# A change to a kernel

A Trainium2 kernel in raw Bass for eight cores. Each change is traced through the code before it is run; then its result is given, and at the end why.

## The inputs

From the reference program:

~~~python
D_MODEL = 2048
BATCH = 1
SEQ = 512
DEPTH = 2
DEC_BATCH = 8
DEC_SEQ = 4
PAST_LEN = 2048
PAGE_SIZE = 128
D_MIX = D_MODEL
HEAD_DIM = 64
D_ATT = D_MIX // 2
N_HEADS = D_ATT // HEAD_DIM
N_KV_HEADS = 4
GROUP = N_HEADS // N_KV_HEADS
D_KV = N_KV_HEADS * HEAD_DIM
WINDOW = 128
ROPE_THETA = 10000.0
D_POOL = D_MIX // 4
POOL_WINDOWS = (2, 4, 8, 16)
N_POOL_GROUPS = len(POOL_WINDOWS)
POOL_GROUP_DIM = D_POOL // N_POOL_GROUPS
POOL_HIST = max(POOL_WINDOWS) - 1
D_SGU = D_MIX - D_ATT - D_POOL
CHUNK = 128
N_SGU_HEADS = 4
SGU_HEAD_DIM = D_SGU // N_SGU_HEADS
SPLIT_SIZES = (D_ATT, D_KV, D_KV, D_ATT, D_POOL, D_POOL, D_SGU, D_SGU, D_SGU)
D_IN = sum(SPLIT_SIZES)
EPS = 1e-6
kernel_name = "hymba_swa_pool_sgu_step"
_drawn_inputs = setup_inputs
def setup_inputs(seed: int = 0) -> dict:
    key = jax.random.key(seed)
    ks = jax.random.split(key, 16)
    nrm = jax.random.normal
    win = min(WINDOW, PAST_LEN)
    return {
        "x_prompt": nrm(ks[0], (BATCH, SEQ, D_MODEL), jnp.float32),
        "x_sample": nrm(ks[1], (DEC_BATCH, DEC_SEQ, D_MODEL), jnp.float32),
        "cache_k": nrm(ks[2], (DEPTH, DEC_BATCH, win, N_KV_HEADS, HEAD_DIM), jnp.float32),
        "cache_v": nrm(ks[3], (DEPTH, DEC_BATCH, win, N_KV_HEADS, HEAD_DIM), jnp.float32),
        "state_pool": nrm(ks[4], (DEPTH, DEC_BATCH, POOL_HIST, D_POOL), jnp.float32),
        "w_in": nrm(ks[5], (DEPTH, D_MODEL, D_IN), jnp.float32) * D_MODEL ** -0.5,
        "w_out": nrm(ks[6], (DEPTH, D_MIX, D_MODEL), jnp.float32) * D_MIX ** -0.5,
        "norm_pre": 1.0 + 0.1 * nrm(ks[7], (DEPTH, D_MODEL), jnp.float32),
        "norm_post": 1.0 + 0.1 * nrm(ks[8], (DEPTH, D_MODEL), jnp.float32),
        "attn_sinks": 0.5 * nrm(ks[9], (DEPTH, N_HEADS), jnp.float32),
        "pool_w": nrm(ks[10], (DEPTH, N_POOL_GROUPS, POOL_GROUP_DIM, POOL_GROUP_DIM), jnp.float32) * POOL_GROUP_DIM ** -0.5,
        "pool_scale": 1.0 + 0.1 * nrm(ks[11], (DEPTH, D_POOL), jnp.float32),
        "sgu_ln_g": 1.0 + 0.1 * nrm(ks[12], (DEPTH, D_SGU), jnp.float32),
        "sgu_ln_b": 0.02 * nrm(ks[13], (DEPTH, D_SGU), jnp.float32),
        "sgu_w": nrm(ks[14], (DEPTH, N_SGU_HEADS, CHUNK, CHUNK), jnp.float32) * CHUNK ** -0.5,
        "sgu_b": 1.0 + 0.1 * nrm(ks[15], (DEPTH, N_SGU_HEADS, CHUNK), jnp.float32),
    }
def setup_inputs(seed=0):
    import zlib
    import numpy as np
    out = dict(_drawn_inputs(seed))
    spreads = {}
    factors = {'attn_sinks': 6.083, 'sgu_ln_b': 2.77}
    for name, (base, spread) in spreads.items():
        noise = np.random.default_rng([zlib.crc32(name.encode()), seed]).standard_normal(out[name].shape)
        drawn = base * np.exp(spread * noise) if base else spread * noise
        out[name] = __import__('jax').numpy.asarray(drawn.astype(out[name].dtype))
    for name, factor in factors.items():
        out[name] = (out[name] * factor).astype(out[name].dtype)
    return out
~~~

## The kernel

This version passes the check below. Parts that the changes do not touch are left out, as marked.

~~~python
from contextlib import ExitStack
import numpy as np
import concourse.bass as bass
from concourse import mybir
F32 = mybir.dt.float32
F32R = mybir.dt.float32r
ALU = mybir.AluOpType
ACT = mybir.ActivationFunctionType
AX_X = mybir.AxisListType.X
P = 128
CORES = 8
D = 2048
KT = D // P
DEPTH = 2
SEQ = 512
CB = SEQ // CORES
WIN = 128
HB = WIN // CB
DT = 4
HD = 64
NH, NKV, GROUP = 16, 4, 4
# ... lines 22 to 30 left out
NCOL = SMP + DT
F = (WIN, 2 * WIN)
SLOTS = (HB + 1, 1)
JG = (0, HB)
NF = tuple(NCOL - f for f in F)
NFMAX = NF[0]
KEYS = WIN + CB
PADH = HIST + 1
EXT = tuple(PADH + s * CB + PADH + DT for s in SLOTS)
VS_LEAD, XB_LEAD = CB, PADH
NB = 56
KV0, VS0, Q0, XB0, U0, GB0, GC0, GA0, OUT0 = 0, 4, 8, 16, 20, 24, 28, 32, 40
COL = {VS0: 4096, Q0: 0, XB0: 2560, U0: 3584, GB0: 3072, GC0: 4608, GA0: 1536}
# ... lines 44 to 52 stand in the diff
A0, S0, SEXP_AT, SPT_AT, SPV_AT, PM0 = (16, 20), (16, 19), (18, 21), (23, 25), (24, 27), (24, 28)
WIN_AT, MASK_AT, BN_AT, STD_AT, LN_AT = ((19, 1), (21, 2)), ((24, 25, 26, 27), (7,)), ((10, 11, 13, 14), (9, 9)), (15, 10), ((23, 24, 25, 26), (11, 11))
TURN_LN, TURN_LNS = ((9, 13), (8, 8)), ((12, 13), (8, 12))
UNIT_EVERY, EXP_AT, DEN_AT, TURN_AT, VALUE_AT, OUT_AT = (1, 2), (0, 1), (0, 2), (1, 3), (2, 5), (2, 6)
GATES = 4
GAIN_AT = (OUT0 + 6, OUT0 + 10, OUT0 + 14, NB)
SILU_AT = OUT0 - 12
UNITS = tuple(NKV * s for s in SLOTS)
UBASE = (0, UNITS[0])
XCHUNKS = (0, 1, 2, 4, 6, 8, 10, 12, 14, KT)
SPLIT_AFTER = (0, 1, 3, 5, 7, 9, 11, 13)
WARM = (12, 5, 16)
ADDS = 2 * KT - 3
NMASK, NTAB, NATT, NPOOL, NSPA, NNORM, OUTS = 2, 4, 4, 3, 2, 2, (8, 4)
SINK_AT, VT_AT = (15, VS0), (VS0 + 2, VS0 + 1)
def grouped(l, n):
    return l == DEPTH - 1 and n >= Q0
def group(n):
    return (n - Q0) // 4
def done_at(l, n):
    if not grouped(l, n):
        return n
    return n - n % 4 + 4 if GA0 <= n < OUT0 else n + 4
def unit_at(l, m, after):
    u, rest = divmod(m - after[l] - A0[l], UNIT_EVERY[l])
    return u if rest == 0 and 0 <= u < UNITS[l] else None
EVAC, GATE, GATED, MIXS = ([{} for _ in range(DEPTH)] for _ in range(4))
for _l in range(DEPTH):
    for _n in range(VS0, NB):
        if grouped(_l, _n):
# ... lines 83 to 86 left out
            elif GB0 <= _n < OUT0 and _n % 4 == 0:
                for _k, _d in enumerate((GATE, GATED, MIXS)):
                    _d[_l].setdefault(_n + 4 + _k - (_k > 0 and _n == OUT0 - 4), []).append(_n if _k < 2 else _n - GB0)
            continue
# ... lines 91 to 100 left out
for _i, _at in enumerate(SPLITS):
    _slot = (_i if _at[0] == 0 else 2 * (_at[1] - Q0) + _at[2]) % HS[_at[0]]
# ... lines 103 to 106 left out
def side_plan(l):
    plan = {}
    def at(n, k, key):
        plan.setdefault((n, k), []).append(key)
    s = SLOTS[l]
    a0, s0 = A0[l], S0[l]
    at(*((VS0, 2), (KV0, 12))[l], ("xsum", 0))
    for i in range((s + HB + 1) // 2):
        at(VT_AT[l], 1, ("vt", i))
    for j in range(s):
        at(TURN_LN[l][0] + j, TURN_LN[l][1], ("ln", j))
    at(*TURN_LNS[l], ("lns", 0))
    for u in range(UNITS[l]):
        at(a0 + u * UNIT_EVERY[l], -1, ("sc", u))
        at(a0 + u * UNIT_EVERY[l], -1, ("sd", u))
        at(a0 + u * UNIT_EVERY[l] + TURN_AT[l], 8 if u else 13, ("tp", u))
        at(a0 + u * UNIT_EVERY[l] + VALUE_AT[l], 6 - 2 * l, ("pv", u))
    at(s0, 15, ("ss", 0))
    at(s0, 15, ("ss", 1))
    at(SPT_AT[l], 2, ("spt", 0))
    at(SPV_AT[l], 2, ("spv", 0))
    for g in range(4):
        at(*((PM0[0] + g, 10), (PM0[1] + g // 2, 2 + 8 * (g % 2)))[l], ("pm", g))
    for h in range(4 if l == 0 else 1):
        at(done_at(l, GC0 + h), 10, ("sg", h))
    if l < DEPTH - 1:
        at(NB - 1, KT, ("ysum", 0))
# ... lines 134 to 140 stand in the diff
        return F[l] - WIN
    if VS0 <= n < Q0:
        return F[l] - VS_LEAD
    if XB0 <= n < U0:
        return F[l] - XB_LEAD
    return F[l]
def dual(l, n):
    return l == 0 and n >= VS0 and 2 * (NCOL - first_col(l, n)) <= 512
def duals(n):
    return sum(dual(0, i) for i in range(n + 1))
def raw_slot(l, m):
    if l == 0:
        return m % RAW1
    return RAW_FIRST[m] if m < len(RAW_FIRST) else RAW_TURN[(m - len(RAW_FIRST)) % len(RAW_TURN)]
LANDS, BEFORE = {}, {}
_last, _uses = {}, {}
for _l in range(DEPTH):
    for _m in range(2 * NB):
        _slot = raw_slot(_l, _m)
        _at = (_l,) + divmod(_m, 2)
        LANDS[_at], BEFORE[_at] = (_slot, _uses.get(_slot, 0) + 1), _last.get(_slot)
        _last[_slot], _uses[_slot] = _at, _uses.get(_slot, 0) + 1
def side_bank(l, kind, i):
    return {"sc": 0, "sd": 1, "vt": i, "xt": i % 2, "ln": 3 - l, "tp": 2, "ss": 2 + i, "spt": 2, "spv": 3, "pm": (i + 1 - l) % 2, "sg": i % 2}.get(kind, 3)
# ... lines 165 to 173 left out
def program(nc, xt, w_units, cos_t, sin_t, mask_t, smask_t, inv_t, wmask_t, tri_t, ident_t, g_pre_t, g_post_t, g_row,
            kc, vc, kc_rows, vc_rows, state_t, sink_t, ssink_t, pool_w, pscale_t, ln_g, ln_b, wt_t, wts_t, bs_t,
            y_out, k_out, v_out, pool_out, vn_out, nk_s, nv_s):
    with ExitStack() as ctx:
        ctx.enter_context(nc.allow_non_contiguous_dma(reason="small parameters and the last columns of a few tiles"))
        def sb(name, shape, dt=F32):
            return ctx.enter_context(nc.sbuf_tensor(name, shape, dt))
        def sem(name):
            return ctx.enter_context(nc.semaphore(name))
        x = sb("x", [P, KT, NCOL])
        mix = sb("mix", [P, KT, NFMAX])
        w = [sb(f"w{j}", [P, HK, P])[:, :, :] for j in range(RAW1)]
        w_hi, w_lo = ([sb(f"{n}{j}", [P, HK, P], F32R) for j in range(HS[0])] for n in ("w_hi", "w_lo"))
        with ExitStack() as first:
            hs = first.enter_context(nc.sbuf_tensor("hs", [P, KT, 2, NCOL], F32R))
        h = sb("h", [P, KT, NFMAX])
        with ExitStack() as groups:
            h2 = groups.enter_context(nc.sbuf_tensor("h2", [P, KT, 2, XB_LEAD + NF[1]], F32R))
        x_tok = h[0:NF[1], :, :].rearrange("p t n -> p (t n)")[:, 0:D]
        g_tok = sb("g_tok", [P, 2 * KT * (XB_LEAD + NF[1])])[0:NF[1], 0:D]
        for parts, n in ((w_hi, "w_hi"), (w_lo, "w_lo")):
            parts += [sb(f"{n}{j}", [P, HK, P], F32R) for j in range(HS[0], HS[1])]
        sb("layer1_rest", [P, 2 * KT * NCOL - KT * NFMAX - 2 * KT * (XB_LEAD + NF[1]) - 2 * (HS[1] - HS[0]) * HK * P])
# ... lines 197 to 208 left out
        cv = sb("cv", [P, NKV * HD])
        sink, ssink = sb("sink", [P, NKV, 2]), sb("ssink", [NH, NKV])
        sink_h = sb("sink_h", [P, NKV, 2])
        poolw, pscale = sb("poolw", [P, 4, P]), sb("pscale", [P, 4])
        lnp = sb("lnp", [P, 2, FEAT])
        wt, wts = sb("wt", [P, 4, SLOTS[0], CB]), sb("wts", [DT, 4, DT])
        bs = sb("bs", [P, 4, NFMAX])
        vz, krot = sb("vz", [P, 2, NCOL]), sb("krot", [P, 2, NCOL])
        ksw = sb("ksw", [P, 2, NCOL])
        v_tok = sb("v_tok", [P, 2 * HB + 2, NKV * HD])
        with ExitStack() as late:
            mix_late = late.enter_context(nc.sbuf_tensor("mix_late", [P, HK, 2, NFMAX], F32R))
# ... lines 221 to 226 stand in the diff
        ps = sb("ps", [NH, NKV, WIN + DT])
        pst = sb("pst", [P, 2, NKV * NH])
        sms, ess = sb("sms", [NH, 6, NKV]), sb("ess", [NH, NKV])
        ext = [sb(f"ext{l}", [P, 4, EXT[l]]) for l in range(DEPTH)]
        win_a, win_b = sb("win_a", [P, EXT[0]]), sb("win_b", [P, EXT[0]])
        vsz = sb("vsz", [P, 4, VS_LEAD + NFMAX])
        vn = sb("vn", [P, 4, FEAT])
        stats, mv, rstd = sb("stats", [P, 4, 6]), sb("mv", [P, 4, 2]), sb("rstd", [P, 4])
        sgt = sb("sgt", [P, 2, NFMAX])
        sgt4 = sgt[:, :, :].rearrange("p a n -> p (a n)")[:, 0:4 * NF[1]].rearrange("p (a n) -> p a n", a=4)
        rms_tok = sb("rms_tok", [P, 2])
        zr = sb("zr", [P, GATES, NFMAX])
        zz = sb("zz", [P, 2, NFMAX + XB_LEAD])
        with ExitStack() as second:
            zt = second.enter_context(nc.sbuf_tensor("zt", [P, 4 * P], F32))
        zl = sb("zl", [P, 2, NFMAX + XB_LEAD])
        rpost = sb("rpost", [P, NFMAX])
        sq = sb("sq", [P, 2, NCOL])
        w += [x[:, t:t + HK, 0:P] for t in (0, HK)] + [vn[:, 1:3, :].rearrange("p j (t c) -> p (j t) c", c=P)]
        mix_flat = mix[:, :, :].rearrange("p t n -> p (t n)")
        mixes = [mix[:, :, :], mix_flat[:, 0:KT * NF[1]].rearrange("p (t n) -> p t n", n=NF[1])]
# ... lines 248 to 253 stand in the diff
        y_junk = sq[0:NF[1], :, :].rearrange("p e n -> p (e n)")[:, 0:4 * P]
        y_sums, y_inv = sb("y_sums", [P, 4]), sb("y_inv", [P, 3])
        Z = [ctx.enter_context(nc.psum_tensor(f"z{j}", [P, 512], F32)) for j in range(NZ)]
# ... lines 257 to 263 stand in the diff
        set_up, kv_used, half_used, z_ready, z_free, evac_done = (sem(n) for n in (
            "set_up", "kv_used", "half_used", "z_ready", "z_free", "evac_done"))
        k_swapped, q_swapped = sem("k_swapped"), sem("q_swapped")
        group_done, zt_ready, h2_hi_ready, h2_ready = sem("group_done"), sem("zt_ready"), sem("h2_hi_ready"), sem("h2_ready")
        lo_ready = sem("lo_ready")
        w_hi_ready, w_split, h_hi_ready, mix_hi_ready, mix_ready = (sem(n) for n in (
            "w_hi_ready", "w_split", "h_hi_ready", "mix_hi_ready", "mix_ready"))
        h_ready, sq_ready, acc_done, x_sum_done = sem("h_ready"), sem("sq_ready"), sem("acc_done"), sem("x_sum_done")
        yg_ready, upd_ready, x_ready, x_ready_v = sem("yg_ready"), sem("upd_ready"), sem("x_ready"), sem("x_ready_v")
        y_squared, y_total, y_rms, y_inv_ready, g_tok_in = (sem(n) for n in ("y_squared", "y_total", "y_rms", "y_inv_ready", "g_tok_in"))
        side_full = [sem(f"side_full{j}") for j in range(4)]
        side_free = [sem(f"side_free{j}") for j in range(4)]
        kv_raw, k_ready, kct_ready, k_halves = sem("kv_raw"), sem("k_ready"), sem("kct_ready"), sem("k_halves")
        max_ready, exp_ready, den_ready, norm_ready = (sem(n) for n in ("max_ready", "exp_ready", "den_ready", "norm_ready"))
        smax_ready, sexp_ready, sprob_ready = sem("smax_ready"), sem("sexp_ready"), sem("sprob_ready")
        wt_ready, pooled_ready = sem("wt_ready"), sem("pooled_ready")
        var_ready, std_ready, vn_ready = sem("var_ready"), sem("std_ready"), sem("vn_ready")
        rms_ready = sem("rms_ready")
        silu_ready, gate_done = sem("silu_ready"), sem("gate_done")
        own_v, y_scaled = sem("own_v"), sem("y_scaled")
        block = ctx.enter_context(nc.Block())
# ... lines 285 to 294 left out
        class Sides:
            def __init__(self, eng, l):
                self.eng, self.l = eng, l
            def bank(self, *key):
                return B[SIDE[(self.l,) + key][0]]
# ... lines 300 to 303 left out
            def wait_full(self, *key):
                b, turn = SIDE[(self.l,) + key]
                self.eng.wait_ge(side_full[b], turn + 1)
# ... lines 307 to 311 left out
            def freed(self, ins, *key):
                ins.then_inc(side_free[SIDE[(self.l,) + key][0]], 1)
        def gate_slot(l, n):
            return zr[:, n % GATES, 0:NF[l]]
        def gate_tile(n):
            return n - GA0 if n >= GA0 else n - GB0 + 8
# ... lines 318 to 324 left out
        def evacuations(l, n):
            if l and n >= Q0:
                return NB - 2 + Q0 - 1 + group(n)
# ... lines 328 to 339 left out
        def used(eng, l, n, hf):
            if n < VS0 and 2 * n + hf < 2 * VS0 - 1:
                eng.wait_ge(kv_used, l * (2 * VS0 - 1) + 2 * n + hf + 1)
            elif n < VS0:
                eng.wait_ge(z_ready, l * NB + VS0)
            elif (l, n, hf) in HALVES:
                eng.wait_ge(half_used, HALVES.index((l, n, hf)) + 1)
            elif grouped(l, n):
                eng.wait_ge(group_done, group(n) + 1)
            else:
                eng.wait_ge(z_ready, l * NB + n + 1)
        def low_ready(eng, at):
            eng.wait_ge(w_split, SPLITS.index(at) + 1)
        def mixed(l, i, part):
            if l:
                return mix2[:, i, part, :]
            if i < HK:
                return hs[:, 2 * i:2 * i + 2, part, 0:NFMAX // 2]
            return mix_late[:, i - HK, part, :]
# ... lines 359 to 362 left out
        def mixer(l, i):
            t = mixes[l][:, OUT_ORDER[i], 0:NF[l]]
            return t.rearrange("p (a n) -> p a n", a=2) if l == 0 and i < HK else t
# ... lines 366 to 378 left out
        def _(sp):
            def load_masks():
                for dst, src in ((mask[:, :, :], mask_t), (smask[:, :], smask_t)):
                    sp.dma_start(dst, src).then_inc(mask_in, 16)
            def load_tables():
                for dst, src in ((wmask[:, :, :], wmask_t), (tri[:, :], tri_t),
                                 (inv[:, :, :].rearrange("p g n -> p (g n)"), inv_t.rearrange("g n -> (g n)").partition_broadcast(P)),
                                 (g_post[:, :], g_post_t)):
                    sp.dma_start(dst, src).then_inc(tab_in, 16)
            def load_turn():
                sp.dma_start(cos[:, :], cos_t).then_inc(rot_in, 16)
                sp.dma_start(sin[:, :], sin_t).then_inc(rot_in, 16)
                sp.dma_start(ident[:, :], ident_t).then_inc(ident_in, 16)
            def load_attention(l):
                for dst, src in ((kct[:, :, 0:WIN], kc[l]), (cv[:, :], vc[l]), (sink[:, :, :], sink_t[l]), (ssink[:, :], ssink_t[l])):
                    sp.dma_start(dst, src).then_inc(att_in, 16)
            def load_pooling(l):
                c0 = EXT[l] - DT - HIST
                for dst, src in ((ext[l][:, :, c0:c0 + HIST], state_t[l]),
                                 (poolw[:, :, :], pool_w[l].rearrange("g c d -> c g d")), (pscale[:, :], pscale_t[l])):
                    sp.dma_start(dst, src).then_inc(pool_in, 16)
            def load_spatial(l):
                j = slice(JG[l], JG[l] + SLOTS[l])
                for dst, src in ((wt[:, :, j, :], wt_t[l][:, :, j, :]), (wts[:, :, :], wts_t[l])):
                    sp.dma_start(dst, src).then_inc(spatial_in, 16)
            def load_norm(l, i):
                sp.dma_start(lnp[:, i, :], (ln_g, ln_b)[i][l].partition_broadcast(P)).then_inc(norm_in, 16)
            def load_bias(l):
                c = slice(NFMAX - NF[l], NFMAX)
                sp.dma_start(bs[:, :, c], bs_t[l][:, c].partition_broadcast(P)).then_inc(bias_in, 16)
            def load_x(t0, t1, q):
                sp.dma_start(x[:, t0:t1, :], xt[:, t0:t1, :]).then_inc(x_in[q], 16)
            def load_half(l, n, hf):
                slot, _ = LANDS[(l, n, hf)]
                before = BEFORE[(l, n, hf)]
                if before in SPLITS:
                    low_ready(sp, before)
                elif before:
                    used(sp, *before)
                elif RAW2 - 2 <= slot < RAW2:
                    sp.wait_ge(x_ready, KT)
                src = w_units[l, n, :, hf * HK * P:(hf + 1) * HK * P].rearrange("p (t c) -> p t c", c=P)
                if (l, n, hf) == (0, 0, 0):
                    sp.dma_start(w[slot][:, 0:VS0, :], src[:, 0:VS0, :]).then_inc(w_first, 16)
                    load_x(XCHUNKS[1], XCHUNKS[2], 1)
                    sp.dma_start(w[slot][:, VS0:HK, :], src[:, VS0:HK, :]).then_inc(w_landed[slot], 16)
                    return
                sp.dma_start(w[slot], src).then_inc(w_landed[slot], 16)
            def write_keys(l):
                evacuated(sp, l, 1)
                evacuated(sp, l, 3)
                for dst, src in ((v_out[l], vz[:, :, NCOL - DT - WIN:NCOL]), (k_out[l], krot[:, :, NCOL - DT - WIN:NCOL])):
                    sp.dma_start(dst, src).then_inc(out_done, 16)
            def write_cache(l):
                for dst, src in ((nk_s[l], kc_rows[l, DT:WIN]), (nv_s[l], vc_rows[l, DT:WIN])):
                    sp.dma_start(dst, src).then_inc(out_done, 16)
            def values_read(key):
                b, turn = SIDE[(0,) + key]
                sp.wait_ge(side_free[b], turn + 1)
            def write_rows(l):
                evacuated(sp, l, U0 - 1)
                sp.wait_ge(vn_ready, sum(SLOTS[:l + 1]) + l + 1)
                sp.dma_start(pool_out[l], ext[l][:, :, EXT[l] - DT - PADH - HIST:EXT[l]]).then_inc(out_done, 16)
                sp.dma_start(vn_out[l], vn[0:DT, 3, :]).then_inc(out_done, 16)
            for l in range(DEPTH):
                late = (RAW1 + 1) // 2
                for n in range(NB):
# ... lines 446 to 466 left out
                        write_rows(0)
                    if l == 0 and n == GA0 - 1:
                        values_read(("spv", 0))
                        sp.wait_ge(max_ready, UNITS[0])
                        load_attention(1)
                    if l == 0 and n == GA0:
                        values_read(("pm", 3))
                        load_pooling(1)
                    if l == 0 and GA0 + 1 <= n <= GA0 + 2:
                        sp.wait_ge(vn_ready, SLOTS[0] + 1)
                        load_norm(1, n - GA0 - 1)
                    if l == 0 and n == GA0 + 4:
                        values_read(("sg", 3))
                        load_spatial(1)
                    if l == 0 and n == GA0 + 5:
                        load_bias(1)
                    if l == DEPTH - 1 and 2 * n == len(RAW_FIRST):
# ... lines 484 to 496 stand in the diff
                        load_half(l, n, hf)
            write_keys(DEPTH - 1)
            write_rows(DEPTH - 1)
            for i, q in ((0, 3), (1, 0), (3, 2)):
                sp.wait_ge(x_ready_v, i + 1)
                c = slice(q * 4 * P, (q + 1) * 4 * P)
                sp.dma_start(y_out[0:CB, c], x_tok[0:CB, c]).then_inc(y_done, 16)
            sp.wait_ge(y_done, 16 * 5)
            sp.wait_ge(out_done, 16 * sum(OUTS))
        @block.tensor
        def _(pe):
            pe.wait_ge(set_up, 2)
            for l in range(DEPTH):
# ... lines 510 to 517 left out
                def xsum(_):
# ... lines 519 to 522 left out
                    return pe.matmul(side.bank("xsum", 0)[:, kv0:NCOL], ones[:, :], acc[:, kv0:NCOL], start=True, stop=True)
                def x_turn(q):
                    pe.wait_ge(x_ready, (DEPTH - 1) * KT)
                    for j in range(4):
                        mm = turn(side.bank("xt", q)[0:nf, j * P:(j + 1) * P], x[:, 4 * q + j, f:NCOL])
                    return mm
                def ysum(_):
                    pe.wait_ge(acc_done, (l + 1) * ADDS)
                    pe.matmul(side.bank("ysum", 0)[:, 0:nf], ones[:, :], acc[:, 0:nf], start=True, stop=False)
# ... lines 532 to 534 left out
                    return pe.matmul(side.bank("ysum", 0)[:, 0:nf], ones[:, :], sq[:, (KT - 1) % 2, 0:nf], start=False, stop=True)
                def rms_turn(_):
                    pe.wait_ge(rms_ready, l + 1)
                    o = side.bank("rt", 0)
                    pe.matmul(o[0:nf, 0:1], rms[0:1, f:NCOL], ident[0:1, 0:1], start=True, stop=True)
                    return pe.matmul(o[0:nf + XB_LEAD, 1:2], rms[0:1, f - XB_LEAD:NCOL], ident[0:1, 0:1], start=True, stop=True)
                def v_turn(i):
# ... lines 542 to 544 left out
                    o = side.bank("vt", i)
                    for e in (2 * i, 2 * i + 1):
# ... lines 547 to 551 left out
                        else:
                            continue
# ... lines 554 to 556 left out
                def scores(u, e):
                    g, j = divmod(u, s)
                    p0 = e * HD
                    evacuated(pe, l, Q0 + 2 * g + 1)
# ... lines 561 to 563 left out
                    return pe.matmul(side.bank(("sc", "sd")[e], u)[:, 0:KEYS], q_rot[p0:p0 + HD, g, j, :, :].rearrange("p e q -> p (e q)"),
                                     keys[p0:p0 + HD, g // 2, kv0 + j * CB:kv0 + j * CB + KEYS], start=True, stop=True)
                def turn_probs(u):
                    pe.wait_ge(norm_ready, ub + u + 1)
                    o = side.bank("tp", u)
# ... lines 569 to 572 left out
                def values(u):
                    g, j = divmod(u, s)
# ... lines 575 to 577 left out
                    o = [side.bank("pv", u)[e * HD:(e + 1) * HD, 0:P] for e in range(2)]
                    for e in range(2):
                        pe.matmul(o[e], v_tok[:, j + e, c], pt[:, u % 2, 2 * e * P:(2 * e + 1) * P], start=True, stop=False)
                    pe.matmul(o[0], v_tok[0:CB, j + HB, c], pt[0:CB, u % 2, P:2 * P], start=False, stop=True)
                    return pe.matmul(o[1], v_tok[CB:P, (j - 1) % (s + HB), c], pt[CB:P, u % 2, P:2 * P], start=False, stop=True)
                def sample_scores(i):
# ... lines 584 to 586 left out
                    for t in range(2):
                        mm = pe.matmul(side.bank("ss", i)[0:NH, t * (WIN + DT):(t + 1) * (WIN + DT)],
                                       q_smp[i * HD:(i + 1) * HD, t, :, :].rearrange("p e t -> p (e t)"), kct[i * HD:(i + 1) * HD, t, :], start=True, stop=True)
                    return mm
                def sample_turn(_):
                    pe.wait_ge(sprob_ready, l + 1)
                    o = side.bank("spt", 0)
# ... lines 594 to 597 left out
                def sample_values(_):
                    side.wait_read("spt", 0)
                    e = s + HB
                    for g in range(NKV):
                        o = side.bank("spv", 0)[0:HD, g * NH:(g + 1) * NH]
                        pe.matmul(o, cv[:, g * HD:(g + 1) * HD], pst[:, 0, g * NH:(g + 1) * NH], start=True, stop=False)
                        mm = pe.matmul(o, v_tok[0:DT, e, g * HD:(g + 1) * HD], pst[0:DT, 1, g * NH:(g + 1) * NH],
                                       start=False, stop=True)
                    return mm
                def pool_mix(g):
                    pe.wait_ge(pooled_ready, l * 4 + g + 1)
                    pe.wait_ge(pool_in, 16 * NPOOL * (l + 1))
                    return pe.matmul(side.bank("pm", g)[:, 0:nf], poolw[:, g, :], mixes[l][:, 8 + g, 0:nf], start=True, stop=True)
                def ln_turn(j):
                    evacuated(pe, l, VS0 + 3)
                    for t in range(4):
                        mm = turn(side.bank("ln", j)[:, t * P:(t + 1) * P], vsz[:, t, j * CB:j * CB + P])
                    return mm
                def lns_turn(_):
                    for t in range(4):
                        mm = turn(side.bank("lns", 0)[0:DT, t * P:(t + 1) * P], vsz[:, t, VS_LEAD + nf - DT:VS_LEAD + nf])
                    return mm
                def spatial(hh):
                    pe.wait_ge(vn_ready, sum(SLOTS[:l + 1]) + l + 1)
                    pe.wait_ge(wt_ready, 5 * (l + 1))
                    for h4 in (hh,) if l == 0 else range(4):
                        o = side.bank("sg", hh)[:, (h4 - hh) * nf:(h4 - hh + 1) * nf]
# ... lines 625 to 628 left out
                jobs = {"xsum": xsum, "ysum": ysum, "xt": x_turn, "rt": rms_turn, "vt": v_turn, "sc": lambda u: scores(u, 0), "sd": lambda u: scores(u, 1), "tp": turn_probs, "pv": values, "ss": sample_scores,
# ... lines 630 to 634 left out
                def landed(n, hf):
                    if (l, n, hf) in SPLITS:
                        low_ready(pe, (l, n, hf))
                    else:
                        slot, use = LANDS[(l, n, hf)]
                        pe.wait_ge(w_landed[slot], 16 * use)
# ... lines 641 to 661 left out
                def group_turn(q):
                    n = Q0 + 4 * q
# ... lines 664 to 685 left out
                def mixers(i):
                    def rhs(part):
                        if part is not None:
                            return mixed(l, i, part)
                        return hs[:, 2 * i:2 * i + 2, :, 0:NFMAX // 2].rearrange("p a e n -> p e a n") if i < HK else mix_late[:, i - HK, :, :]
# ... lines 691 to 694 left out
                for k in range(KT):
                    (n, hf), kk = divmod(k // 2, 2), k % 2
# ... lines 697 to 711 left out
                for n in range(VS0, NB):
                    side_jobs(n, -1)
                    if grouped(l, n):
                        q = group(n)
                        if n == Q0:
# ... lines 717 to 721 left out
                        elif n % 4 == 0:
                            evacuated(pe, l, GA0 + 3 if n < OUT0 + 12 else OUT0 - 1)
# ... lines 724 to 727 left out
                        continue
# ... lines 729 to 731 left out
                    for i in range(KT):
                        if i % HK == 0:
                            landed(n, i // HK)
# ... lines 735 to 737 left out
                        mm = product(Z[n % NZ][:, 0:(NCOL - c0) * (2 if two else 1)], n, i, i % HK, i // HK,
                                     columns(i, c0) if n < OUT0 else mixers(i), two)
                        if i == HK - 1:
# ... lines 741 to 744 left out
        def _(act):
# ... lines 746 to 748 left out
            def split(l, n, hf):
# ... lines 750 to 753 left out
                if (l, n, hf) == (0, 0, 0):
                    act.wait_ge(w_first, 16)
                    c = VS0
                    act.activation(w_hi[0][:, 0:c, :], w[slot][:, 0:c, :], ACT.Copy).then_inc(hi_first, 1)
                act.wait_ge(w_landed[slot], 16 * use)
                if SHARER[(l, n, hf)]:
                    used(act, *SHARER[(l, n, hf)])
                act.activation(w_hi[WHERE[(l, n, hf)]][:, c:HK, :], w[slot][:, c:HK, :], ACT.Copy).then_inc(w_hi_ready, 1)
            def second_sum(l, n):
                if dual(l, n):
# ... lines 764 to 767 left out
                    act.activation(zl[:, n % 2, 0:c], Z[n % NZ][:, c:2 * c], ACT.Copy).then_inc(lo_ready, 1)
            def split_mixer(l, i):
                hi, _, src = split_tiles(l, i)
                act.wait_ge(gate_done, parts_done(l, i))
                act.activation(hi, src, ACT.Copy).then_inc(mix_hi_ready, 1)
            for l in range(DEPTH):
# ... lines 774 to 776 left out
                def root(key, dst, src):
                    side.wait_full(key, 0)
                    side.freed(act.activation(dst, src, ACT.Sqrt, bias=eps[:, 0:1]), key, 0)
                def probs_out(u):
                    side.wait_full("tp", u)
                    o = side.bank("tp", u)
                    side.freed(act.activation(pt[:, u % 2, :], o[:, 0:3 * P], ACT.Copy), "tp", u)
# ... lines 784 to 789 left out
                def normalise(u):
                    act.wait_ge(den_ready, ub + u + 1)
                    for hp in range(2):
                        ins = act.activation(prob[:, u % 2, hp, :], prob[:, u % 2, hp, :], ACT.Copy, scale=sm[:, u % 2, 5, hp:hp + 1])
                    ins.then_inc(norm_ready, 1)
                def swap_query(n):
                    act.wait_ge(z_free, duals(n))
                    for q in range(4):
                        a, b = q * 32, (q ^ 1) * 32
                        act.activation(zz[a:a + 32, 1, 0:nf], zz[b:b + 32, 0, 0:nf], ACT.Copy).then_inc(q_swapped, 1)
                def swap_key(t):
# ... lines 801 to 803 left out
                    for q in range(4):
                        a, b = q * 32, (q ^ 1) * 32
                        act.activation(ksw[a:a + 32, t, kv0:NCOL], krot[b:b + 32, t, kv0:NCOL], ACT.Copy).then_inc(k_swapped, 1)
                def swap_halves(t):
                    act.wait_ge(k_ready, 2 * l + t + 1)
                    for e in range(2):
                        a, b = e * HD, (1 - e) * HD
                        act.activation(ksw[a:a + HD, t, kv0:NCOL], krot[b:b + HD, t, kv0:NCOL], ACT.Copy).then_inc(k_halves, 1)
                def attended(u):
                    g, j = divmod(u, s)
                    side.wait_full("pv", u)
                    o = side.bank("pv", u)[:, 0:P].rearrange("p (i q) -> p i q", i=2)
                    side.freed(act.activation(mixes[l][:, 2 * g:2 * g + 2, j * CB:(j + 1) * CB], o, ACT.Copy), "pv", u)
                def v_out_token(i):
                    side.wait_full("vt", i)
                    o = side.bank("vt", i)
# ... lines 820 to 824 left out
                    for e, size in parts:
                        ins = act.activation(v_tok[0:size, e, :], o[0:size, (e % 2) * 256:(e % 2 + 1) * 256], ACT.Copy)
                        if e == 0:
                            act.activation(v_tok[CB:P, s + HB - 1, :], o[0:CB, 0:256], ACT.Copy)
                    side.freed(ins, "vt", i)
# ... lines 830 to 835 left out
                def sample_probs_out():
                    side.wait_full("spt", 0)
                    o = side.bank("spt", 0)
                    act.activation(pst[:, 0, :], o[:, 0:NKV * NH], ACT.Copy)
                    side.freed(act.activation(pst[0:DT, 1, :], o[0:DT, NKV * NH:2 * NKV * NH], ACT.Copy), "spt", 0)
                def sample_attended():
                    side.wait_full("spv", 0)
                    for e in range(2):
                        o = side.bank("spv", 0)[0:HD, 0:NKV * NH].rearrange("p (i e t) -> p i e t", e=2, t=DT)[:, :, e, :]
                        ins = act.activation(mixes[l][e * HD:(e + 1) * HD, 0:8, nf - DT:nf], o, ACT.Copy)
                    side.freed(ins, "spv", 0)
                def silu(n):
# ... lines 848 to 852 left out
                    if n > GB0:
                        act.wait_ge(gate_done, parts_done(l, n - GB0) - 1)
                    act.activation(zr[:, :, 0:nf], turned_group(n), ACT.Silu).then_inc(silu_ready, 1)
                for t in range(KT):
                    gain = g_pre[:, l * KT + t:l * KT + t + 1]
                    if l == 0:
                        if t == 0:
                            act.wait_ge(g_in, 16)
                        if t in XCHUNKS:
                            act.wait_ge(x_in[XCHUNKS.index(t)], 16)
                        act.activation(hs[:, t, 0, :], x[:, t, :], ACT.Copy, scale=gain).then_inc(h_hi_ready, 1)
                        if t in SPLIT_AFTER:
                            split(0, *divmod(SPLIT_AFTER.index(t), 2))
# ... lines 866 to 868 left out
                    else:
                        act.wait_ge(x_ready, (l - 1) * KT + t + 1)
                        act.activation(h[:, t, :], x[:, t, kv0:NCOL], ACT.Copy, scale=gain).then_inc(h_ready, 1)
# ... lines 872 to 874 left out
                if l == 0:
                    for m in range(len(SPLIT_AFTER), 2 * VS0 + 2):
                        split(l, *divmod(m, 2))
                else:
                    root("xsum", rms[:, kv0:NCOL], side.bank("xsum", 0)[:, kv0:NCOL])
                    act.wait_ge(h_ready, (l + 1) * KT)
                    for t in range(0, KT, 4):
                        act.activation(h2[:, t:t + 4, 0, :], h[:, t:t + 4, WIN - XB_LEAD:], ACT.Copy).then_inc(h2_hi_ready, 1)
                    act.wait_ge(out_done, 16 * OUTS[0] * l)
                for n in range(VS0):
                    act.wait_ge(z_ready, l * NB + n + 1)
                    dst = vz[:, n, kv0:NCOL] if n < 2 else krot[:, n - 2, kv0:NCOL]
                    act.activation(dst, Z[n][:, 0:NCOL - kv0], ACT.Copy).then_inc(kv_raw, 1)
                    if l == 0 and n == 1:
                        split(l, VS0 + 1, 0)
                if l == 0:
                    root("xsum", rms[:, kv0:NCOL], side.bank("xsum", 0)[:, kv0:NCOL])
                for m in range(VS0, STEPS[l]):
                    if l and m % 4 == 0 and Q0 < m <= OUT0:
                        q = group(m) - 1
                        act.wait_ge(group_done, q + 1)
                        if q:
                            act.wait_ge(z_ready, l * NB + Q0 + 4 * q)
                        c = NCOL - first_col(l, Q0 + 4 * q)
                        side.wait_read("rt", 0)
                        i = int(c > nf)
                        act.activation(zt[0:c, :], Z[q % 2][0:c, :], ACT.Copy, scale=rms_tok[0:c, i:i + 1]).then_inc(zt_ready, 1)
# ... lines 902 to 911 left out
                    if l == 0 and Q0 < m <= XB0:
# ... lines 913 to 915 left out
                    if l and m == VS0 + 3:
                        side.wait_full("rt", 0)
                        act.activation(rms_tok[0:nf, 0:1], side.bank("rt", 0)[0:nf, 0:1], ACT.Copy)
                        side.freed(act.activation(rms_tok[0:nf + XB_LEAD, 1:2], side.bank("rt", 0)[0:nf + XB_LEAD, 1:2], ACT.Copy), "rt", 0)
# ... lines 920 to 939 left out
                        normalise(u)
                    if l and v is not None:
                        probs_out(v)
                    if SEXP_AT[l] <= m < SEXP_AT[l] + 2:
                        sample_exps(m - SEXP_AT[l])
                    if m == VS0 + 3:
                        evacuated(act, l, 3)
                        act.activation(kct[:, :, WIN:WIN + DT], krot[:, :, SMP:NCOL], ACT.Copy).then_inc(kct_ready, 1)
                    if VS0 + 3 <= m < VS0 + 5:
                        swap_halves(m - VS0 - 3)
                    for g in range(4):
                        if m != PM0[l] + (g if l == 0 else g // 2):
                            continue
# ... lines 953 to 962 stand in the diff
                        side.freed(act.activation(vn[:, j, :], side.bank("ln", j)[:, :], ACT.Copy), "ln", j)
                    if m == TURN_LNS[l][0]:
                        side.wait_full("lns", 0)
                        side.freed(act.activation(vn[0:DT, 3, :], side.bank("lns", 0)[0:DT, :], ACT.Copy), "lns", 0)
                    if m == STD_AT[l]:
                        act.wait_ge(var_ready, l + 1)
                        act.activation(rstd[:, 0:s], mv[:, 0:s, 1], ACT.Sqrt, bias=eps[:, 0:1])
                        act.activation(rstd[0:DT, 3:4], mv[0:DT, 3:4, 1], ACT.Sqrt, bias=eps[0:DT, 0:1]).then_inc(std_ready, 1)
                    if m == done_at(l, OUT0) + 2:
                        act.activation(eps2[:, :], eps[:, :], ACT.Sqrt)
                    last = l == 0 and m == OUT0
                    for i in () if last else MIXS[l].get(m, ()):
                        split_mixer(l, i)
# ... lines 976 to 989 left out
                if l < DEPTH - 1:
                    root("ysum", rms[:, 0:nf], side.bank("ysum", 0)[:, 0:nf])
                else:
# ... lines 993 to 996 left out
                    act.activation(y_tok[2], y_tok[2], ACT.Copy, scale=y_inv[0:nf, 2:3]).then_inc(y_scaled, 1)
                    act.wait_ge(x_ready_v, 3)
                    act.dma_start(y_out[0:CB, 4 * P:8 * P], x_tok[0:CB, 4 * P:8 * P]).then_inc(y_done, 16)
                    act.wait_ge(x_ready_v, 4)
                    act.dma_start(y_out[CB:nf, :], x_tok[CB:nf, :]).then_inc(y_done, 16)
        @block.vector
        def _(dve):
            own = Own(dve, own_v)
            def split(l, n, hf):
                at = (l, n, hf)
                if at in SPLITS:
                    c = 0
                    if at == (0, 0, 0):
                        c = VS0
                        dve.wait_ge(hi_first, 1)
                        dve.tensor_tensor(w_lo[0][:, 0:c, :], w[LANDS[at][0]][:, 0:c, :], w_hi[0][:, 0:c, :].bitcast(F32), ALU.subtract).then_inc(lo_first, 1)
                    dve.wait_ge(w_hi_ready, SPLITS.index(at) + 1)
                    dve.tensor_tensor(w_lo[WHERE[at]][:, c:HK, :], w[LANDS[at][0]][:, c:HK, :], w_hi[WHERE[at]][:, c:HK, :].bitcast(F32), ALU.subtract
# ... lines 1015 to 1021 left out
            for l in range(DEPTH):
# ... lines 1023 to 1026 left out
                def evacuate(n):
# ... lines 1028 to 1036 left out
                    if dual(l, n):
# ... lines 1038 to 1041 left out
                        if Q0 <= n < XB0:
# ... lines 1043 to 1049 left out
                    elif n < Q0:
                        ins = scaled(vsz[:, n - VS0, 0:VS_LEAD + nf], c0, NCOL)
# ... lines 1052 to 1057 left out
                    elif l and n < U0:
                        lead = SMP - c0
                        dve.tensor_copy(ext[l][:, :, 0:lead], z[:, :, 0:lead])
                        ins = dve.tensor_copy(ext[l][:, :, EXT[l] - DT:EXT[l]], z[:, :, lead:nc_])
                    elif l:
                        ins = dve.tensor_copy(mixes[l][:, 12:16, :], z)
                    elif n < U0:
                        g = n - XB0
                        scaled(ext[l][:, g, 0:SMP - c0], c0, SMP)
                        ins = scaled(ext[l][:, g, EXT[l] - DT:EXT[l]], SMP, NCOL)
# ... lines 1068 to 1072 left out
                def query_sums(n):
                    own.settle()
                    t = n - Q0
                    a, b = (v[:, :, 0:CB].rearrange("p (g e) n -> p g e n", e=2) for v in turned_q)
                    dve.tensor_tensor(q_rot[:, t // 2:t // 2 + 2, 0, :, :], a, b, ALU.add)
                    for g in range(2):
                        for e in range(2):
                            a, b = (v[e * HD:(e + 1) * HD, 2 * g:2 * g + 2, CB:nf] for v in turned_q)
                            ins = dve.tensor_tensor(q_smp[g * HD:(g + 1) * HD, t // 4, e:GROUP:2, :], a, b, ALU.add)
                    ins.then_inc(evac_done, 1)
                def queries(n):
                    t = n - Q0
                    p0 = (t // 2 % 2) * HD
                    a, b = (zz[:, i, 0:nf - DT].rearrange("p (j q) -> p j q", j=s) for i in range(2))
                    dve.tensor_tensor(q_rot[:, t // 2, 0:s, t % 2, :], a, b, ALU.subtract)
                    for e in range(2):
                        hh = (t % 2) * 2 + e
                        a, b = (zz[e * HD:(e + 1) * HD, i, nf - DT:nf] for i in range(2))
                        ins = dve.tensor_tensor(q_smp[p0:p0 + HD, t // 4, hh, :], a, b, ALU.subtract)
                    return ins
                def turn_query(n):
                    dve.wait_ge(q_swapped, 4 * (n - Q0 + 1))
# ... lines 1095 to 1104 left out
                def windows(g):
# ... lines 1106 to 1111 left out
                    a, e = ext[l][:, g, :], EXT[l]
# ... lines 1113 to 1122 left out
                    for p0, p1, c0 in ((0, nf - DT, PADH), (nf - DT, nf, e - DT)):
                        ins = dve.tensor_tensor(mixes[l][:, 8 + g, p0:p1], mixes[l][:, 8 + g, p0:p1], a[:, c0:c0 + p1 - p0], ALU.subtract)
# ... lines 1125 to 1137 left out
                def maxima(u):
                    g, j = divmod(u, s)
                    c = sm[:, u % 2, :, :]
                    for e, key in enumerate(("sc", "sd")):
                        side.wait_full(key, u)
                        apart(dve)
                        side.freed(dve.tensor_tensor_reduce(prob[:, u % 2, e, :], side.bank(key, u)[:, 0:KEYS], mask[:, JG[l] + j, :],
# ... lines 1145 to 1156 left out
                def sample_read():
                    for i in range(2):
                        side.wait_full("ss", i)
                        side.freed(dve.tensor_tensor(ps[:, i:NKV:2, :],
                                                     side.bank("ss", i)[0:NH, 0:2 * (WIN + DT)].rearrange("p (e k) -> p e k", e=2),
# ... lines 1162 to 1179 left out
                def gate(n):
# ... lines 1181 to 1185 left out
                    elif n == GA0:
                        side.wait_read("pv", UNITS[l] - 1)
                        side.wait_read("spv", 0)
                    apart(dve)
                    if GC0 <= n < GA0:
                        hh = n - GC0
                        if l:
                            dve.wait_ge(bias_in, 16 * (l + 1))
                            side.wait_full("sg", 0)
                            side.freed(dve.tensor_tensor(sgt4, side.bank("sg", 0)[:, 0:4 * nf].rearrange("p (a n) -> p a n", a=4),
# ... lines 1196 to 1200 left out
                    dve.tensor_tensor(o, o, a, ALU.mult).then_inc(gate_done, 1)
                if l == 0:
                    for t in range(KT):
# ... lines 1204 to 1208 left out
                        if t in SPLIT_AFTER:
                            split(0, *divmod(SPLIT_AFTER.index(t), 2))
# ... lines 1211 to 1213 left out
                    for m in range(len(SPLIT_AFTER), 2 * VS0 + 3):
                        split(l, *divmod(m, 2))
                    dve.wait_ge(rot_in, 32)
                else:
# ... lines 1218 to 1232 left out
                    dve.wait_ge(out_done, 16 * OUTS[0] * l)
# ... lines 1234 to 1250 left out
                for m in range(VS0, STEPS[l]):
# ... lines 1252 to 1264 left out
                    if l == 0 and Q0 < m <= XB0:
# ... lines 1266 to 1280 left out
                    if m in MASK_AT[l]:
                        for hh in range(4) if l else (MASK_AT[l].index(m),):
# ... lines 1283 to 1322 left out
                    if l and m in (Q0 + 5, Q0 + 9):
                        query_sums(m - 5)
                    for n in EVAC[l].get(m, ()):
                        if GC0 <= n < GA0:
# ... lines 1327 to 1368 left out
        def _(pool):
            pool.memset(ones[:, :], 1.0 / D).then_inc(set_up, 1)
            pool.memset(eps[:, :], EPS).then_inc(set_up, 1)
            for l in range(DEPTH):
                pool.memset(ext[l][:, :, PADH + SLOTS[l] * CB:PADH + SLOTS[l] * CB + 1], 0.0).then_inc(set_up, 1)
# ... lines 1374 to 1418 left out
def lay_out_shared(a):
    w_in = a["w_in"].reshape(DEPTH, KT, P, -1)
    w_out = a["w_out"].reshape(DEPTH, KT, P, -1)[:, OUT_ORDER]
    units = []
# ... lines 1423 to 1432 left out
    units = np.stack(units, 1)
# ... lines 1434 to 1468 left out
~~~

## The check

Each version is built for the chip and then run in the instruction-level simulator with its race detector on. The run must end, and the outputs must be finite and agree with the reference within bounds. A version can fail by a data race, a semaphore race, a deadlock, NaN or inf, wrong values, a read of memory that it has not written, or a refusal by the build. The simulator fills memory that was never written with NaN and refuses most reads of bytes that still belong to an earlier tile.

## Change 1, to the kernel above

~~~diff
--- before.py
+++ after.py
@@ -44,9 +44,10 @@
 KV_COLS = (1280, 1408, 1024, 1152)
 OUT_ORDER = list(range(8, 16)) + list(range(0, 8))
 HK = KT // 2
-RAW1, RAW2, RAW3 = 5, 10, 15
-RAW_FIRST = (0, 1, 2, 3, 4, 5, 6, 7, 0, 1, 2, 3, 8, 9, 4, 5, 6, 7, 0, 1, 2, 3, 8, 9, 4, 7, 0, 1, 2, 3, 8, 9)
-RAW_TURN = (10, 11, 12, 13, 14, 4, 7, 0, 1, 2, 3, 8, 9)
+RAW1, RAW2, RAW3, RAW4 = 5, 10, 15, 19
+RAW_FIRST = (5, 6, 7, 15, 16, 17, 18, 2, 3, 4, 0, 1, 5, 6, 7, 17, 18, 8, 9, 2, 3, 4, 0, 1, 7, 18)
+RAW_TURN = (10, 11, 12, 13, 14, 8, 9, 2, 3, 4, 0, 1, 7)
+AHEAD = tuple(GA0 + 5 + 2 * i for i in range(7))
 HS = (3, 5)
 LEAD = (1, 2)
 NZ = 4
@@ -134,7 +135,7 @@
     else:
         at(VS0 + 2, 4, ("rt", 0))
         for q in range(4):
-            at(Q0 + q, 8, ("xt", q))
+            at(Q0 + q // 2, 8 * (q % 2), ("xt", q))
     return plan
 def first_col(l, n):
     if n < VS0:
@@ -221,6 +222,8 @@
         with ExitStack() as late:
             mix2 = late.enter_context(nc.sbuf_tensor("mix2", [P, KT, 2, NF[1]], F32R))
         q_rot, q_smp = sb("q_rot", [P, NKV, SLOTS[0], 2, CB]), sb("q_smp", [P, 2, GROUP, DT])
+        with ExitStack() as units:
+            w_units_raw = units.enter_context(nc.sbuf_tensor("w_units_raw", [P, HK * P], F32))
         prob = sb("prob", [P, 2, 2, KEYS])
         pt = sb("pt", [P, 2, 3 * P])
         sm, es = sb("sm", [P, 2, 6, 2]), sb("es", [P, 2, 2])
@@ -248,6 +251,9 @@
         w += [mix_flat[:, KT * NF[1] + i * HK * P:KT * NF[1] + (i + 1) * HK * P].rearrange("p (t c) -> p t c", c=P) for i in range(2)]
         x_flat = x[:, :, :].rearrange("p t n -> p (t n)")
         w += [x_flat[:, i * HK * P:(i + 1) * HK * P].rearrange("p (t c) -> p t c", c=P) for i in range(RAW3 - RAW2)]
+        spare = [v_tok[:, :, :].rearrange("p e n -> p (e n)"), vsz[:, :, :].rearrange("p t n -> p (t n)"),
+                 q_rot[:, :, :, :, :].rearrange("p g j e q -> p (g j e q)"), w_units_raw[:, :]]
+        w += [v[:, 0:HK * P].rearrange("p (t c) -> p t c", c=P) for v in spare]
         sq_flat = sq[:, :, :].rearrange("p e n -> p (e n)")
         turned_q = [sq[:, i, 0:4 * NF[1]].rearrange("p (a n) -> p a n", a=4) for i in range(2)]
         y_tok = [v_tok[0:NF[1], 2 * q:2 * q + 2, :].rearrange("p e n -> p (e n)") for q in range(3)] + [zt[0:NF[1], :]]
@@ -257,7 +263,7 @@
         B = [ctx.enter_context(nc.psum_tensor(f"side{j}", [P, 512], F32)) for j in range(4)]
         x_in = [sem(f"x_in{q}") for q in range(len(XCHUNKS) - 1)]
         w_first, hi_first, lo_first = sem("w_first"), sem("hi_first"), sem("lo_first")
-        w_landed = [sem(f"w_landed{j}") for j in range(RAW3)]
+        w_landed = [sem(f"w_landed{j}") for j in range(RAW4)]
         mask_in, tab_in, rot_in, ident_in, g_in, att_in, out_done, y_done = (sem(n) for n in (
             "mask_in", "tab_in", "rot_in", "ident_in", "g_in", "att_in", "out_done", "y_done"))
         pool_in, spatial_in, norm_in, bias_in = (sem(n) for n in ("pool_in", "spatial_in", "norm_in", "bias_in"))
@@ -484,13 +490,19 @@
                         for q in range(4):
                             b, turn = SIDE[(l, "xt", q)]
                             sp.wait_ge(side_full[b], turn + 1)
-                        low_ready(sp, (l,) + divmod(max(m for m, v in enumerate(RAW_FIRST) if v in (5, 6)), 2))
+                        used(sp, l, *divmod(max(m for m, v in enumerate(RAW_FIRST) if v in (5, 6)), 2))
                     if l == DEPTH - 1 and n == OUT0 + 8:
                         sp.wait_ge(group_done, group(OUT0))
                         for r0, r1 in ((0, CB), (CB, NF[1])):
                             sp.dma_start(g_tok[r0:r1, :], g_row.partition_broadcast(r1 - r0)).then_inc(g_tok_in, 16)
+                    if l == 0 and n == AHEAD[0]:
+                        values_read(("pv", UNITS[0] - 1))
+                    if l == 0 and n in AHEAD:
+                        load_half(DEPTH - 1, *divmod(AHEAD.index(n), 2))
                     for hf in range(2):
                         m = 2 * n + hf
+                        if l == DEPTH - 1 and m < len(AHEAD):
+                            continue
                         c = m + (m > 0)
                         if l == 0 and c + 1 < len(XCHUNKS):
                             load_x(XCHUNKS[c], XCHUNKS[c + 1], c)
@@ -953,10 +965,10 @@
                         act.wait_ge(pool_in, 16 * NPOOL * (l + 1))
                         side.wait_full("pm", g)
                         side.freed(act.activation(mixes[l][:, 8 + g, 0:nf], side.bank("pm", g)[:, 0:nf], ACT.Copy, scale=pscale[:, g:g + 1]), "pm", g)
-                    q = m - Q0
-                    if l == DEPTH - 1 and 0 <= q < 4:
-                        side.wait_full("xt", q)
-                        side.freed(act.activation(x_tok[:, q * 4 * P:(q + 1) * 4 * P], side.bank("xt", q)[0:nf, :], ACT.Copy), "xt", q)
+                    for q in range(4):
+                        if l == DEPTH - 1 and m == Q0 + q // 2:
+                            side.wait_full("xt", q)
+                            side.freed(act.activation(x_tok[:, q * 4 * P:(q + 1) * 4 * P], side.bank("xt", q)[0:nf, :], ACT.Copy), "xt", q)
                     j = m - TURN_LN[l][0]
                     if 0 <= j < s:
                         side.wait_full("ln", j)
~~~

### Trace

1. The diff, in order.
   - Constants: RAW4 = 19. RAW_FIRST shrinks to 26 entries and RAW_TURN is reordered. AHEAD is 37, 39, ..., 49, since GA0 = 32.
   - side_plan: the "xt" jobs move to Q0 + q // 2 at k = 0 or 8.
   - Allocation: `w_units_raw`, [P, 1024] F32, is opened after q_rot/q_smp and closed at once.
   - `w` gains slots 15 to 18: v_tok, vsz, q_rot, w_units_raw.
   - `w_landed` grows to 19 semaphores.
   - SP: `low_ready` becomes `used` at n = 13. A `values_read(("pv", 11))` stands at n = 37. Layer-1 halves 0 to 6 are loaded inside layer 0, and skipped later.
   - ACT: the xt copies follow the new times.

2. Shapes. The left-out lines set NCOL, but SLOTS = (3, 1) and F = (128, 256) fit NF = (196, 68) and NCOL = 324. Layer-1 halves 0..6 take slots 5, 6, 7, 15, 16, 17, 18. They load at layer-0 n = 37, 39, 41, 43, 45, 47, 49.

3. Slots 5 and 6 are x[:, 0:8, 0:128] and x[:, 8:16, 0:128]. Does layer 0 still need those columns at n = 37? They feed the hs split and the sums at the start of layer 0. Layer 1's own reads begin at kv0 = 128, and x_turn reads from column 256. The chain through pv 11 lies well after the hs split, so this closes.

4. Slot 7 is vn[:, 1:3, :]. Its last layer-0 reader is the spatial product, job "sg" at n = 28 to 31. SP waits `values_read(("sg", 3))` at n = GA0 + 4 = 36, ahead of the load at n = 41. Layer 1 writes only vn[:, 0] and vn[0:DT, 3]. No conflict.

5. Slot 15 is v_tok[:, 0:4, :], 1024 of 1536 floats. PE reads it in `values(u)`, the last at about n = 16 + 11 + 2 = 29. The wait for pv 11's side_free covers this. The sample read uses entry 5, which lies outside the slot. In layer 1, ACT writes v_tok after `side.wait_full("vt", i)`, and PE issues vt at n = 5, after the KV products that consume half 3. The Trainium skill's TensorE page states that matmuls complete in program order, so the write follows the reads.

6. Slot 16 is vsz: 4 × 260 = 1040 floats, enough for 1024. Layer-0 readers are ln_turn and lns_turn near n = 9 to 13, long past by n = 45. Layer 1's evacuations rewrite it from n = 4 on, after half 4 (n = 2) has been multiplied. That one holds too.

7. Slot 17 is q_rot, floats 0..1023. Under its own name it is last read by `scores` for u = 11 near n = 27, which pv 11 covers. But who else owns those bytes? The allocation reads:
   `mix_late = late.enter_context(nc.sbuf_tensor("mix_late", [P, HK, 2, NFMAX], F32R))` inside a `with ExitStack() as late:` that closes, then the same for mix2, and then `q_rot, q_smp = sb(...)`. Closing the stack returns the space, as it does for hs, whose region is refilled by h, g_tok (on h2's bytes), w_hi and w_lo 3 and 4, and `layer1_rest`, whose size is the remainder of hs. So mix_late starts where q_rot starts.
   Bytes: mix_late is 8 × 2 × 196 × 4 = 12544. q_rot is 6144, q_smp 128, prob 3072, pt 3072, totalling 12416; sm and es bring it to 12528. mix_late therefore spans q_rot, q_smp, prob, pt and a little more.

8. When is mix_late live? `mixed` returns `mix_late[:, i - HK, part, :]` for layer 0 and i ≥ 8. Those i come from gate tiles n = 32 to 39 (MIXS stores `_n - GB0`), and `gate` at `n == GA0` first waits on pv and spv, which fits an overlay that begins when attention ends. PE then uses `columns(i, c0) if n < OUT0 else mixers(i)`, with `for i in range(KT)`. So every output unit n = 40 to 55 of layer 0 reads all of mix_late.

9. Does SP wait for those reads before loading slot 17? At n = 47 it calls load_half(1, 2, 1). Layer 0 only uses slots m % 5, so `BEFORE[(1, 2, 1)]` is None, and slot 17 is not in 8..9, so `sp.wait_ge(x_ready, KT)` is skipped. The DMA starts with no wait of its own.
   What did SP wait for earlier? Half m of layer 0 waits for half m − 5. Before n = 47's own halves, SP has issued through m = 93, so it has waited for at most m = 88, the first half of n = 44. PE still has to read mix_late for units 45 to 55. The pv 11 wait refers to n = 29, before mix_late is even filled.

10. The overlap: slot 17's 1024 floats cover mix_late rows of 392 floats each, i = 8, 9 and most of 10. The DMA writes weights there while PE reads the split mixer values, with nothing ordering the two. The DMA page of the Trainium skill gives the completion semaphore as the ordering an author has, and here the DMA's issue is not behind any PE increment for units 45 to 55.

11. Slot 18: w_units_raw begins at byte 6144 + 128 = 6272 of the region, floats 1568 to 2591, which are mix_late i = 12 to 14. It loads at n = 49, with `BEFORE` None again. SP has then waited for halves to about m = 92, n = 46. Units 47 to 55 remain to be read, so the second overlap is of the same kind. In layer 1 the overlay with prob and pt would be in order: half 25 (n = 12) is split before scores start at n = 20.

12. Remaining places. The xt jobs use banks 0 and 1 in turn, and ACT copies at m = 8 and 9 match the PE times. x_tok lies over h, but PE's raw reads of h end at n = 7, before xt 0 in queue order. `used(sp, 1, 6, 1)` concerns a half that is not split, so the change from low_ready is coherent. SP's xt wait at n = 13 needs PE only to n = 9, whose weights are already requested. No deadlock appears at n = 37, since the pv 11 inputs do not depend on later loads.

13. Forecast. Two early loads write into storage that mix_late still occupies until layer 0's last output unit. The missing order does not depend on timing, and both transfers are issued on every schedule. Corrupted sums would follow as well, but the race detector should object first: DMA write against TensorE reads of the same SBUF bytes.

Verdict before the run: it fails with a data race (chance of passing: 4 in 100).

### Result

The version failed with a data race.

~~~text
RaceCondition: Single-core race (core 0)
WRITE(q_rot) without proper synchronization with prior op READ(mix_late) which is PE instruction #1711, but this WRITE is only synchronized with PE instructions through #1693. The current op is SDMA packets on HWDGE queue of SP (qSPDynamicHW) engines 0,1,2,3,4,5,6,7,8,9,10,11,12,13,14,15 (#150 on engine 0).
Prior Instruction I-2649 :  PE Matmult out=[dt.float32@z3_set:[[512, 128], [1, 196]]] in=[dt.float32r@mix_late_set:[[3136, 128], [1, 196]], dt.float32r@w_lo0_set:[[1024, 128], [1, 128]]] start_tensor_calc=False stop_tensor_calc=False tile_size=(128, 128) tile_position=(0, 0) 
Current Instruction I-302 :  SP DMACopy out=[dt.float32@q_rot_set:[[1536, 128], [1, 1024]]] in=[dt.float32@in_w_units_set+15205376:[[2048, 128], [1, 1024]]] queue=qSPDynamicHW mode=Copy oob_is_err=True cce_op=AluOpType.bypass single_packet=False ant_dge_precooked=True  update:S[w_landed17]+=16
~~~

## Trying a fix

Steps 9 and 10 found it: I-302, adding to `w_landed17`, fills slot 17 (`q_rot`); PE #1711 reads `mix_late`, with order only through #1693. Step 11 names slot 18's twin. Both need `z_ready` at `NB`, so both loads must leave layer 0's SP loop.

~~~diff
--- before.py
+++ after.py
@@ -48,5 +48,5 @@
 RAW_FIRST = (5, 6, 7, 15, 16, 17, 18, 2, 3, 4, 0, 1, 5, 6, 7, 17, 18, 8, 9, 2, 3, 4, 0, 1, 7, 18)
 RAW_TURN = (10, 11, 12, 13, 14, 8, 9, 2, 3, 4, 0, 1, 7)
-AHEAD = tuple(GA0 + 5 + 2 * i for i in range(7))
+AHEAD = tuple(GA0 + 5 + 2 * i for i in range(5))
 HS = (3, 5)
 LEAD = (1, 2)
@@ -422,4 +422,6 @@
                 elif before:
                     used(sp, *before)
+                elif slot >= RAW4 - 2:
+                    sp.wait_ge(z_ready, NB)
                 elif RAW2 - 2 <= slot < RAW2:
                     sp.wait_ge(x_ready, KT)
~~~

Five halves still load early. Halves 5 and 6 go out in layer 1, after all 56 layer-0 units have been multiplied, so no `mix_late` read remains. Every layer-0 weight load is issued before that wait, so it closes no cycle; later uses of slots 17 and 18 keep their own waits. The remaining risk is a second fault among the moved `xt` copies over `h`, whose ordering rests on left-out lines, or in slots 15 and 16. Chance of passing: 80 in 100.

The patched version passed the check.

The pass confirms that `z_ready` at `NB` orders slots 17 and 18 and closes no cycle; the forecast's doubt about the `xt` copies rested on left-out lines. It cures the fault, though it was not run on a chip, and gives up two of the seven early loads. Slot 18's wait was not tested alone. "both loads must leave layer 0's SP loop" is too strong: the end of its n = 55 pass, after both halves, precedes no layer-0 load.

## Why change 1 failed

An aliased buffer is free only after the last read of the values that its bytes still hold, under whichever name. `mix_late` and `q_rot` share bytes because the closed `with ExitStack() as late:` returns its space. Before the change no weight slot lay on these bytes.

A chip would be exposed too: weights could replace mixer values while TensorE still needs them. The skill's DMA page says that DMA engines do not wait on semaphores; a wait stands on the issuing sequencer.

The trace in hindsight. The forecast was right. Steps 7 to 10 decided it, down to the half, slot, n = 47 and the overlaid rows.

Step 9 is likely wrong on where the unordered reads start in "PE still has to read mix_late for units 45 to 55": they likely start at unit 43. The message's `z3` means n % 4 = 3, and 18 instructions after #1693 cannot span units 45 and 46, each with at least 16 products. The reason is likely that `low_ready` waits for a split, not for PE. Step 11's "Units 47 to 55 remain" likely starts too late in the same way.

Step 8 cites the `MIXS` lines of the grouped branch; layer 0's are left out. No run reported the slot 18 overlap of step 11 by itself, and the patched version orders both loads.

To carry over. When a prefetch is moved earlier into a buffer named by an alias, list every tensor sharing those bytes and check that the load is ordered after the last use of each one whose values are in the bytes at that time. A tensor that is filled there later must instead have its first write ordered after the last read of the loaded data. Check also whether a recycling wait means "read by PE" or only "split".
